# A change to a kernel

A Trainium2 kernel in raw Bass. Each change is traced through the code before it is run; then its result is given, and at the end why.

## The inputs

From the reference program:

~~~python
D_MODEL = 1024
BATCH = 1
SEQ = 256
DEPTH = 2
N_MEM = 256
D_MIX = D_MODEL
CONV_HEADS = 4
CONV_DIM = D_MIX // 4
CONV_WIDTH = 3
REC_HEADS = 4
REC_DIM = D_MIX // 2
REC_HEAD_DIM = REC_DIM // REC_HEADS
REC_EXPAND = 128
REC_FDIM = REC_HEADS * REC_EXPAND
CHUNK = 64
POOL_DIM = D_MIX - CONV_DIM - REC_DIM
POOL_WINDOWS = (2, 4, 8, 16)
POOL_GROUP = POOL_DIM // len(POOL_WINDOWS)
D_IN = 3 * CONV_DIM + 2 * REC_FDIM + 2 * REC_DIM + POOL_DIM
CA_HEADS = 4
CA_HEAD_DIM = D_MODEL // CA_HEADS
D_FF = 2816
ALPHA = (2.0 * DEPTH) ** 0.25
BETA = (8.0 * DEPTH) ** -0.25
LN_EPS = 1e-5
RMS_EPS = 1e-6
DEPTH_2 = 1
PLE_DIM = 256
LRU_WIDTH = D_MODEL
LRU_BLOCKS = 8
LRU_BLOCK = LRU_WIDTH // LRU_BLOCKS
CONV_WIDTH_2 = 4
LRU_C = 8.0
LRU_A_MIN = 0.9
LRU_A_MAX = 0.999
GLA_HEADS = 4
GLA_DK = D_MODEL // 2 // GLA_HEADS
GLA_DV = D_MODEL // GLA_HEADS
GLA_RANK = 16
GLA_TAU = 16.0
GLA_CHUNK = 64
N_EXPERTS = 32
TOP_K = 4
D_FF_2 = D_MODEL
SWIGLU_LIMIT = 7.0
SWIGLU_ALPHA = 1.702
def setup_inputs(seed=0):
    out = dict(first_inputs(seed))
    for name, value in second_inputs(seed + 1).items():
        if name != "x":
            out[name + "_2"] = value
    return out
def setup_inputs(seed=0):
    import zlib
    import numpy as np
    out = dict(_drawn_inputs(seed))
    spreads = {}
    factors = {'rec_norm_g': 4.74,
     'pool_scale': 3.691,
     'ln2_g_2': 8.66,
     'ln2_b_2': 8.146,
     'w_ple_gate_2': 23.656,
     'b_ple_gate_2': 200.0,
     'p_2': 5.97,
     'w_ple_2': 5.932}
    for name, (base, spread) in spreads.items():
        noise = np.random.default_rng([zlib.crc32(name.encode()), seed]).standard_normal(out[name].shape)
        drawn = base * np.exp(spread * noise) if base else spread * noise
        out[name] = __import__('jax').numpy.asarray(drawn.astype(out[name].dtype))
    for name, factor in factors.items():
        out[name] = (out[name] * factor).astype(out[name].dtype)
    return out
~~~

## The kernel

This version passes the check below. Parts that the changes do not touch are left out, as marked.

~~~python
from contextlib import ExitStack, contextmanager
import numpy as np
import concourse.bass as bass
from concourse import mybir
F32 = mybir.dt.float32
F32R = mybir.dt.float32r
U8 = mybir.dt.uint8
ALU = mybir.AluOpType
ACT = mybir.ActivationFunctionType
AX = mybir.AxisListType
P = 128
T = 256
TT = T // P
D = 1024
# ... lines 15 to 29 left out
CAP = 64
# ... lines 31 to 37 left out
Q, K, PR, SU, FQ, FK, AA, AX_, V, Y = 0, 1024, 2048, 3072, 4096, 5120, 6144, 7168, 7680, 9728
MEMT, KT, VM, CC, UP = 11776, 13824, 15872, 17920, 18432
PU, SA, SB, PM, TC = 8704, 18948, 19492, 20036, 20548
XC, XA, R, IG, TH = 11776, 13824, 13824, 15904, 17952
WORK = 20804
HDH, HDL, MEMH = Q, PR, MEMT
WH, XH, XL, ML = 6, 9, 10, 11
LNP = {0: KT, 1: PR, 2: KT, 3: IG, "A": IG, "B": IG}
BDOWN, BUPROWS, ROUTER, BEFORE = 5120, TH + 1024, 20000, 20256
# ... lines 47 to 66 left out
    def __init__(self, book, sem, key, unit=1):
        self.book, self.sem, self.key, self.unit = book, sem, key, unit
        self.n, self.loops = 0, []
    def add(self, name):
        self.n += 1
        assert (self.key, name) not in self.book.place, (self.key, name)
        self.book.place[self.key, name] = (self.n, tuple(self.loops))
        return self.sem
    def at(self, name, plus=0, **iters):
        if self.book.old_place is None:
            return 1
        n, loops = self.book.old_place[self.key, name]
        v = plus + n
        for loop in loops:
            per = self.book.old_per[self.key, loop]
            it = iters[loop] if loop in iters else self.book.iters[loop]
            if per and not (isinstance(it, int) and it == 0):
                v = v + it * per
        return v * self.unit
# ... lines 86 to 100 left out
class Fork:
# ... lines 102 to 104 left out
        self.most = list(self.start)
# ... lines 106 to 119 left out
    def level(self, branch, ln):
        mark = (self.name, "level")
        self.book.place[ln.key, mark + (branch,)] = (ln.n, ())
        if self.book.old_place is not None:
            most = max(self.book.old_place[ln.key, mark + (b,)][0] for b in ("few", "many"))
            if most > ln.n:
                self.eng.wait_ge(ln.sem, ln.n)
                self.eng.sem_inc(ln.sem, most - ln.n)
# ... lines 128 to 150 left out
def program(nc, book, a):
    book.iters = {}
    with ExitStack() as ctx:
# ... lines 154 to 157 left out
        with nc.sbuf_tensor("ring", [P, RING, SLOT], F32) as ring, nc.sbuf_tensor("work", [P, WORK], F32) as work:
# ... lines 159 to 162 left out
        work_halves, at = {}, 0
# ... lines 164 to 170 left out
        hn = sb("hn", [P, TT, D])
        hT = sb("hT", [P, DT, T])
        ident = sb("ident", [P, P])
        ones = sb("ones", [P, P])
# ... lines 175 to 183 left out
        small = sb("small", [P, 64])
        most = sb("most", [P, 1], mybir.dt.int32)
# ... lines 186 to 192 left out
        ps = ctx.enter_context(nc.psum_tensor("ps", [P, 8, 512], F32))
        loaded = [line(f"loaded{s}", 16) for s in range(SPARE + 2)]
        used = [line(f"used{s}") for s in range(SPARE + 2)]
        emptied = [line(f"emptied{b}") for b in range(8)]
        pe_full = line("pe_full")
        act_done = line("act_done")
        dve_done = line("dve_done")
# ... lines 200 to 202 left out
        sel_ready = line("sel_ready")
        h_ready = line("h_ready")
        x_in = [line(f"x_in{t}", 16) for t in range(TT)]
        lnp_in = line("lnp_in", 16)
# ... lines 207 to 217 left out
        def w(off, size, shape=None, **kw):
            v = work[:, off:off + size]
            return v.rearrange(shape, **kw) if shape else v
# ... lines 221 to 281 left out
        def before_ln(tag):
            n, L = tag if len(tag) == 2 else (tag[0], 0)
            return {0: ("x",) if L == 0 else (3, L - 1), 1: (0, L), 2: (1, L), 3: (2, L), "A": (3, LAYERS - 1),
                    "B": ("A",)}[n]
# ... lines 286 to 312 left out
        def _(sp):
            xin = a["x"].rearrange("a (t p) n -> p (a t) n", p=P)
            sp.dma_start(ident[:], a["c_ident"]).then_inc(x_in[0].add("ident"), 16)
            for t in range(TT):
                sp.dma_start(h[:, t, :], xin[:, t, :]).then_inc(x_in[t].add("x"), 16)
            pos, size = [0], [WH]
            def load(name, src, shape, part=P, **kw):
                s = pos[0] % size[0]
                pos[0] += 1
# ... lines 322 to 332 left out
            def load_pair(name, second, src):
                n = pos[0] % len(CELLS)
                pos[0] += 2
# ... lines 336 to 347 left out
                if s == RING:
                    sp.wait_ge(dve_done.sem, dve_done.at(("y", "g", 3)))
                elif s == RING + 2:
# ... lines 351 to 357 stand in the diff
                dst = w(lo - off, 2 * step, "p (s n) -> p s n", s=2)[:, :, off:off + SLOT]
                sp.dma_start(dst, src.rearrange("p (s n) -> p s n", s=2)).then_inc(loaded[s].sem, 16)
            def load_spare(name, second, src):
# ... lines 361 to 367 left out
            def rows(wt, k0, n=2):
                return wt.rearrange("(k p) n -> p k n", p=P)[:, k0:k0 + n, :]
            def ln_params(tag, g, b, i=0):
                at = LNP[tag[0]]
                sp.wait_ge(h_ready.sem, h_ready.at(("h", before_ln(tag))))
                for half, x in enumerate((g, b)):
                    sp.dma_start(w(at + half * D, D), x[i:i + 1, :].to_broadcast([P, D]))\
                        .then_inc(lnp_in.add((tag, half)), 16)
            def params():
# ... lines 377 to 384 left out
                for b, group in enumerate((COLS1, COLS2)):
# ... lines 386 to 496 left out
            sp.dma_start(w(BEFORE, 256), a["c_moe"].rearrange("p a n -> p (a n)")).then_inc(tables.add("before"), 16)
# ... lines 498 to 555 left out
        def _(pe):
# ... lines 557 to 560 left out
            def open_bank(b, name):
                emptied[b].add(name)
                pe.wait_ge(emptied[b].sem, emptied[b].at(name))
            def evacuated(b, name):
                pe.wait_ge(emptied[b].sem, emptied[b].at(name, 1))
# ... lines 566 to 571 left out
            def full(mm, name):
                mm.then_inc(pe_full.add(name), 1)
# ... lines 574 to 624 left out
            def transposes(tag, t, src):
                b = t_bank(tag, t)
                open_bank(b, ("T", tag, t))
                open_bank(b + 1, ("T", tag, t))
                for k in range(DT):
                    if tag != ("x",) and k == 0:
                        pe.wait_ge(dve_done.sem, dve_done.at(("hn half", tag, t)))
                    if tag != ("x",) and k == 4:
                        normed(tag, t)
                    mm = pe.transpose(ps[:, b + k // 4, (k % 4) * P:(k % 4) * P + P], src[:, t, strip(tag, k)],
                                      ident[:])
                full(mm, ("T", tag, t))
            def normed(tag, t):
                pe.wait_ge(dve_done.sem, dve_done.at(("hn", tag, t)))
# ... lines 639 to 700 left out
            def ffn(tag, before, after):
# ... lines 702 to 712 left out
                def hid(c):
                    def lhs(kk, t):
# ... lines 715 to 989 left out
            def w2o_part(j, kk, t, halves_of=(0, 1)):
                s, tok = slot_of[f"w2o{j}"], slice(t * P, t * P + P)
                if j:
                    high, low = out_high(j), ring_halves[s]
                    x_high, x_low = y_high(j)[:, kk, tok], y_low(j)[:, kk, tok]
                    terms = ((x_high, high), (x_low, high), (x_high, low))
                else:
                    terms = ((yT[:, kk, tok], ring[:, s, :]),)
                for half in halves_of:
                    o = kk * D + half * 512
                    for n, (x, wt) in enumerate(terms):
                        mm = pe.matmul(ps[:, acc_bank(after, t) + half, :], x, wt[:, o:o + 512],
# ... lines 1002 to 1010 left out
            after = ("A",)
            y_part(0)
            for t in range(TT):
                open_bank(acc_bank(after, t), "w2o")
                open_bank(acc_bank(after, t) + 1, "w2o")
# ... lines 1016 to 1018 left out
            def w2o_last(t):
                for half in range(2):
                    for kk in range(2):
                        mm = w2o_part(3, kk, t, (half,))
                    if half == 0:
                        full(mm, ("half", after, t))
# ... lines 1025 to 1030 left out
            full(w2o_last(0), ("t0", after))
# ... lines 1032 to 1035 left out
            transposes(after, 0, hn)
            release(w2o_last(1), "w2o3")
            def router(t):
                turned_copied(after, t)
                open_bank(2 * t, ("router", t))
                pe.matmul(ps[:, 2 * t, 0:32], ones[0:1, :], brout[0:1, :], start=True, stop=False)
# ... lines 1042 to 1044 left out
                full(mm, ("router", t))
            def embedding(t, half):
                b = acc_bank(after, t) + half
                open_bank(b, ("ple", t, half))
                for kk in range(2):
                    mm = pe.matmul(ps[:, b, :], w(PTURN + kk * T + t * P, P),
                                   w(V + kk * D + half * 512, 512), start=(kk == 0), stop=(kk == 1))
                full(mm, ("ple", t, half))
            pe.wait_ge(ple_in.sem, ple_in.at("wple"))
            turned_copied(after, 0)
            open_bank(1, "ptok")
            for t in range(TT):
                for kt in range(2):
                    mm = pe.transpose(ps[:, 1, kt * T + t * P:kt * T + t * P + P],
                                      w(PTOK + t * 256 + kt * P, P), ident[:])
# ... lines 1060 to 1092 stand in the diff
                        open_bank(4 + 2 * t + half, "bd")
                        mm = pe.matmul(ps[:, 4 + 2 * t + half, :], group(work, t, half)[:, GT:GT + P],
                                       group(work, t, half)[:, BDOWN:BDOWN + 512], start=True, stop=True)
                full(mm, "bd")
# ... lines 1097 to 1099 left out
            def whole_rows(name, lhs, is_first, is_last, here=False):
                s = slot_of[name] if here else arrived(name)
                for kk in range(2):
                    for t in range(TT):
                        for half in range(2):
                            mm = pe.matmul(ps[:, 4 + 2 * t + half, :], lhs(kk, t),
                                           cell(s)[:, kk * D + half * 512:kk * D + half * 512 + 512],
                                           start=(is_first and kk == 0), stop=(is_last and kk == 1))
                mm.then_inc(used[s].sem, 1)
            def gather_rows(name):
                open_bank(2, name)
                for t in range(TT):
                    for half in range(2):
                        mm = pe.matmul(ps[half * CAP:half * CAP + CAP, 2, :], work[:, GS + t * CAP:GS + t * CAP + CAP],
                                       h[:, t, half * 512:half * 512 + 512], start=(t == 0), stop=(t == TT - 1))
                full(mm, name)
            def combine(name):
                for t in range(TT):
                    for half in range(2):
                        lo = half * CAP
                        mm = pe.matmul(ps[:, 4 + 2 * t + half, :], work[lo:lo + CAP, GGT + t * P:GGT + t * P + P],
                                       work[lo:lo + CAP, YS:YS + 512], start=False, stop=False,
                                       skip_group_check=True)
                        if name == "end few":
                            full(mm, (name, t, half))
                if name != "end few":
# ... lines 1126 to 1132 stand in the diff
                            pe.matmul(ps[:, 4 + 2 * t + half, :], group(work, t, half)[:, GT:GT + P],
                                      group(spare, t, half)[:, 0, 0:512], start=False, stop=False,
                                      skip_group_check=True)
                def gate_up(ph):
                    for x in range(2):
                        open_bank(x, (ph, "gu", x))
                    def gate_up_half(k, x):
                        s = slot_of[weight(ph, "u", k)]
                        for lo, c0 in ((0, 0), (CAP, D)):
                            mm = pe.matmul(ps[lo:lo + CAP, x, :], work[:, XG + k * CAP:XG + k * CAP + CAP],
# ... lines 1143 to 1154 left out
                    for x in range(2):
                        for k in (DT - 2, DT - 1):
# ... lines 1157 to 1161 left out
                            elif k == DT - 1:
                                full(mm, (ph, "gu", 0))
                def combine_last():
                    pe.wait_ge(emptied[3].sem, emptied[3].at((TURN, "y"), 1, few=TURNS - 1))
                    pe.wait_ge(emptied[2].sem, emptied[2].at((TURN, "GT"), 1, few=TURNS - 1))
                    combine((LAST, "back"))
                def rows_turned(name, turned_name):
                    evacuated(2, name)
                    open_bank(0, turned_name)
                    for b in range(4):
                        mm = pe.transpose(ps[:, 0, b * P:b * P + P],
                                          rows_of[:, bass.ds(CH * (b // 2) + b % 2, P, step=2)], ident[:])
                    full(mm, turned_name)
                def turned(ph, x):
                    pe.wait_ge(emptied[x].sem, emptied[x].at((ph, "gu", x), 1))
                    emptied[x].add((ph, "gut", x))
                    for f in range(4):
                        mm = pe.transpose(ps[:, x, f * P:f * P + P],
                                          gut[:, bass.ds(512 * x + f, P, step=4)], ident[:])
                    full(mm, (ph, "gut", x))
                def gates_turned(ph):
                    open_bank(2, (ph, "GT"))
                    if ph == LAST:
                        pe.wait_ge(dve_done.sem, dve_done.at("last gates"))
                    for t in range(TT):
                        mm = pe.transpose(ps[:, 2, t * P:t * P + P], work[:, GG + t * P:GG + t * P + P], ident[:])
                    full(mm, (ph, "GT"))
                def down(ph):
                    open_bank(3, (ph, "y"))
                    for j in range(4):
# ... lines 1192 to 1195 left out
                        for kk in range(2):
                            f = 2 * j + kk
                            for half in range(2):
                                mm = pe.matmul(ps[half * CAP:half * CAP + CAP, 3, :],
                                               work[:, ACTS + f * CAP:ACTS + f * CAP + CAP],
                                               cell(s)[:, kk * D + half * 512:kk * D + half * 512 + 512],
                                               start=(f == 0), stop=(f == DT - 1))
                        mm.then_inc(used[s].sem, 1)
                def expert(ph):
# ... lines 1205 to 1207 left out
                    if ph != LAST:
                        pe.wait_ge(sel_ready.sem, sel_ready.at((ph, "sel")))
# ... lines 1210 to 1224 left out
                pe.wait_ge(dve_done.sem, dve_done.at("rows in"))
# ... lines 1226 to 1234 left out
            def many():
# ... lines 1236 to 1271 left out
                for t in range(TT):
                    for half in range(2):
# ... lines 1274 to 1277 left out
                        full(mm, ("end many", t, half))
                for b in range(4):
                    gate_bias("many", b)
            def gate_bias(branch, b):
# ... lines 1282 to 1284 left out
                mm = pe.matmul(ps[:, b, 0:n], ones[0:1, :], ring[0:1, row, lo:lo + n], start=True, stop=False)
                if b == 4:
                    mm.then_inc(used[row].sem, 1)
            def gate_part(b, j, last_part):
                t, lo, n = PARTS[b]
                s = slot_of[f"pg{j}"]
                for kk in range(2):
                    k, tok, strip_ = 2 * j + kk, slice(t * P, t * P + P), slice(kk * D + lo, kk * D + lo + n)
                    if split_gate(t, j):
                        high, low = ring_halves[GATE_HIGH[j]], ring_halves[s]
                        terms = [(xh, high), (xl, high), (xh, low)]
                    else:
                        terms = [(hT, ring[:, s, :])]
                    for i, (x, wt) in enumerate(terms):
                        mm = pe.matmul(ps[:, b, 0:n], x[:, k, tok], wt[:, strip_], start=False,
                                       stop=(last_part and kk == 1 and i == len(terms) - 1))
                return mm
            def gate_projection(branch):
                last = ("B", branch)
                def last_turn(t):
                    b = t_bank(last, t)
                    for x in range(2):
                        open_bank(b + x, ("T", last, t))
                        if branch == "many":
                            pe.wait_ge(dve_done.sem, dve_done.at(("hn" if x else "hn half", last, t)))
                        for k in range(4):
                            mm = pe.transpose(ps[:, b + x, k * P:k * P + P], hn[:, t, strip(last, 4 * x + k)], ident[:])
                        full(mm, ("T half", last, t, x))
                def turned_part(t, j):
# ... lines 1314 to 1316 left out
                    else:
                        b = t_bank(last, t) + j // 2
                        evacuated(b, ("T", last, t))
# ... lines 1320 to 1324 left out
                for j in (0, 2):
# ... lines 1326 to 1329 left out
                    if j == 0:
                        full(mm, ("pg plain", branch))
# ... lines 1332 to 1338 left out
                full(mm, ("pg", 0, branch))
                split_turned(1)
                for b in (2, 3, 4):
                    for j in (1, 3, 0, 2):
                        if b == 2 and split_gate(1, j):
                            low_made(j)
# ... lines 1345 to 1353 stand in the diff
            n = pe.value_load(most[0:1, 0:1])
            with pe.If(n < CAP + 1):
                few()
# ... lines 1357 to 1363 left out
        def _(act):
            def done(ins, name):
                ins.then_inc(act_done.add(name), 1)
            def mine(name):
                act.wait_ge(act_done.sem, act_done.at(name))
            def copy_out(bank, dst, src=None):
                nc.scalar.copy(dst, ps[:, bank, :] if src is None else src).then_inc(emptied[bank].sem, 1)
            def pe_group(name):
                act.wait_ge(pe_full.sem, pe_full.at(name))
            def bank_empty(b, name):
                act.wait_ge(emptied[b].sem, emptied[b].at(name, 1))
            def high(name):
                s = slot_of[name]
                act.wait_ge(loaded[s].sem, loaded[s].at(name))
                nc.scalar.copy(second_half(high_of(name)[:], name), second_half(ring[:, s, :], name))\
# ... lines 1379 to 1395 left out
            def x_high(tag, t):
# ... lines 1397 to 1400 left out
                done(nc.scalar.copy(xh[:, :, tok], hT[:, :, tok]), ("xhigh", tag, t))
            def root_table():
                nc.scalar.activation(small[:, 61:62], epsc[:, 0:1], ACT.Sqrt)
# ... lines 1404 to 1406 left out
            def ln(tag, gname, i, between=None):
                parts = tail_of(tag)
                for t in range(TT):
# ... lines 1410 to 1414 left out
                    if t == 1 and tag[0] != "A":
                        next_high(parts[1])
                    evac_T(tag, t, gname, i)
                    if tag[0] != "A":
                        x_high(tag, t)
                        next_high(parts[0 if t == 0 else 2])
            def ffn(tag):
# ... lines 1422 to 1457 left out
                for c in range(1, 11):
# ... lines 1459 to 1466 left out
                    if opening and c == 5:
                        pe_group("params")
                        nc.scalar.copy(cols[:, 0:230], ps[:, 0, 0:230])
                        nc.scalar.copy(cols[:, 256:288], ps[:, 0, 256:288]).then_inc(emptied[0].sem, 1)
# ... lines 1471 to 1495 left out
            def mix(L):
# ... lines 1497 to 1523 left out
                act.wait_ge(h_ready.sem, h_ready.at(("h", (0, L))))
# ... lines 1525 to 1625 left out
            nc.scalar.copy(work[0:16, FQ:FQ + T], ps[0:16, 0, 0:T]).then_inc(emptied[0].sem, 1)
# ... lines 1627 to 1656 left out
            act.wait_ge(h_ready.sem, h_ready.at(("h", (3, LAYERS - 1))))
# ... lines 1658 to 1684 left out
            for b in range(4, 8):
                t, half = (b - 4) // 2, b % 2
                copy_out(b, work[:, V + t * D + half * 512:V + t * D + half * 512 + 512])
# ... lines 1688 to 1690 left out
            gob = hn[:].rearrange("p t n -> p (t n)")
# ... lines 1692 to 1719 left out
            def weight_high(j):
                s = slot_of[f"w2o{j}"]
                act.wait_ge(loaded[s].sem, loaded[s].at(f"w2o{j}"))
                done(nc.scalar.copy(out_high(j), ring[:, s, :]), ("out high", j))
            def rounded(j):
                act.wait_ge(dve_done.sem, dve_done.at(("y", "g", 1 if j == 1 else 3)))
                done(nc.scalar.copy(y_high(j), yT[:, 2 * j:2 * j + 2, :]), ("y high", j))
# ... lines 1727 to 1737 left out
            ln(("A",), ("ln1_g_2", "ln1_b_2"), 0, turned_p)
            for t in range(TT):
                act.wait_ge(dve_done.sem, dve_done.at(("rmax", t)))
                done(nc.scalar.activation(work[:, GATES + t * 32:GATES + t * 32 + 32],
                                          work[:, LOGIT + t * 32:LOGIT + t * 32 + 32], ACT.Exp,
                                          bias=small[:, 40 + t:41 + t]), ("rexp", t))
            pe_group("bup")
            nc.scalar.copy(w(BUP, 512, "p (i r) -> p r i", r=4), ps[:, 3, :].rearrange("p (r i) -> p r i", r=4))\
                .then_inc(emptied[3].sem, 1)
            def embedded(t, half):
                pe_group(("ple", t, half))
                copy_out(acc_bank(("A",), t) + half, w(PLE + t * D + half * 512, 512))
# ... lines 1750 to 1758 stand in the diff
                    copy_out(0, w(XG, 512, "p (x b c) -> p b x c", x=2, b=4),
                             ps[:, 0, :].rearrange("p (b x c) -> p b x c", b=4, x=2))
                def expert(ph):
                    pe_group((ph, "gu", 0))
# ... lines 1763 to 1774 left out
                    pe_group((ph, "GT"))
                    nc.scalar.copy(w(GGT, 256), ps[:, 2, 0:256]).then_inc(emptied[2].sem, 1)
                    slot_used(act, weight(ph, "d", 3))
                    copy_out(3, w(YS, 512))
# ... lines 1779 to 1784 stand in the diff
                    for i in range(1, LAST):
                        expert(i)
                expert(LAST)
            def many():
                def expert(ph):
                    for j in range(4):
                        act.wait_ge(emptied[2 * (j % 2)].sem, emptied[2 * (j % 2)].at((ph, "all", "g", j), 1))
# ... lines 1792 to 1797 stand in the diff
                        expert(i)
                expert(LAST)
            def gated(branch):
                last = ("B", branch)
# ... lines 1802 to 1811 left out
                def pg_high(j):
# ... lines 1813 to 1815 left out
                    done(nc.scalar.copy(ring_halves[GATE_HIGH[j]][:], ring[:, s, :]), ("pg high", j, branch))
# ... lines 1817 to 1820 left out
                def turned_high(t):
                    for b in range(2):
                        bank_empty(t_bank(last, t) + b, ("T", last, t))
                    done(nc.scalar.copy(gate_halves(xh, t), gate_halves(hT, t)), ("gate high", t, branch))
# ... lines 1825 to 1834 left out
                nc.scalar.activation(small[:, 62:63], epsc[:, 0:1], ACT.Sigmoid)
                for b, (t, lo, n) in enumerate(PARTS):
                    pe_group(("pg", b if t else 0, branch))
                    done(nc.scalar.activation(w(SGB + t * D + lo, n), ps[:, b, 0:n], ACT.Sigmoid),
                         ("gate", t, lo, branch))
            act.wait_ge(dve_done.sem, dve_done.at("most"))
            fork = Fork(book, act, "experts", [act_done])
            n = act.value_load(most[0:1, 0:1])
            with act.If(n < CAP + 1):
# ... lines 1844 to 1852 left out
        def _(dve):
            v = nc.vector
            links = [0]
            def done(ins, name):
                ins.then_inc(dve_done.add(name), 1)
            def link(ins):
                links[0] += 1
                name = ("link", links[0])
                ins.then_inc(dve_done.add(name), 1)
                dve.wait_ge(dve_done.sem, dve_done.at(name))
            def mine(name):
                dve.wait_ge(dve_done.sem, dve_done.at(name))
            def pe_group(name):
                dve.wait_ge(pe_full.sem, pe_full.at(name))
            def act_event(name):
                dve.wait_ge(act_done.sem, act_done.at(name))
            def bank_empty(b, name, **iters):
                dve.wait_ge(emptied[b].sem, emptied[b].at(name, 1, **iters))
# ... lines 1871 to 1908 left out
            def ln(tag, gname, i, alpha, between=None):
                parts = tail_of(tag)
                dve.wait_ge(h_ready.sem, h_ready.at(("h", before_ln(tag))))
# ... lines 1912 to 2236 left out
            for lv, nm in enumerate(("go2", "go3", "mb0", "mb1", "mb2", "mb3", "ga0"), 2):
# ... lines 2238 to 2246 left out
                if lv == 8:
                    mine("scan")
# ... lines 2249 to 2256 left out
            mine(("mb", 3))
# ... lines 2258 to 2263 left out
            for j in range(2):
                mine(("ga", j))
                times("ma", j)
            for j in range(4):
# ... lines 2268 to 2276 left out
                link(v.tensor_tensor(x, x, hn[:].rearrange("p t n -> p (t n)")[:, 512 * j:512 * j + 512], ALU.mult))
                if j >= 2:
                    mine(("ga", j))
                    times("ma", j)
                mine(("ma", j))
# ... lines 2282 to 2295 left out
            def best(t):
                lg, top, at = w(LOGIT + 32 * t, 32), w(TOP + 16 * t, 8), w(TOP + 16 * t + 8, 8)
                chosen = w(CHOSEN + 32 * t, 32)
                pe_group(("router", t))
                v.tensor_copy(lg, ps[:, 2 * t, 0:32]).then_inc(emptied[2 * t].sem, 1)
                bank_empty(2 * t, ("router", t))
                link(v.max(top, lg))
                done(v.tensor_scalar(small[:, 40 + t:41 + t], w(TOP + 16 * t, 1), -1.0, None, ALU.mult), ("rmax", t))
                link(v.max_index(top_at[:, t, :], top, lg))
                link(v.tensor_copy(at, top_at[:, t, :]))
                link(v.tensor_scalar(chosen, w(IOTA, 32), w(TOP + 16 * t + 8, 1), None, ALU.is_equal))
                for j in range(1, TOPK):
                    ins = v.scalar_tensor_tensor(out=chosen, in0=w(IOTA, 32), scalar=w(TOP + 16 * t + 8 + j, 1),
                                                 in1=chosen, op0=ALU.is_equal, op1=ALU.add)
                    if j < TOPK - 1:
                        link(ins)
                return ins
# ... lines 2313 to 2324 stand in the diff
            link(v.tensor_reduce(small[:, 42:44], w(GATES, 64, "p (t e) -> p t e", t=TT), AX.X, ALU.add))
            link(v.reciprocal(small[:, 42:44], small[:, 42:44]))
            for t in range(TT):
                x = work[:, GATES + 32 * t:GATES + 32 * t + 32]
                ins = v.tensor_scalar(x, x, small[:, 42 + t:43 + t], None, ALU.mult)
# ... lines 2330 to 2342 stand in the diff
                for b in range(4, 8):
# ... lines 2344 to 2359 stand in the diff
                    for t in range(TT):
                        pos, _, gate = of_expert(e, t)
                        ins = v.tensor_scalar(w(GG + t * P, P), w(IOTA, P), pos, gate, ALU.is_equal, ALU.mult)
                    if ph == LAST:
                        done(ins, "last gates")
                    else:
                        select(e + 1, (ph, "sel"))
                    for x in range(2):
                        pe_group((ph, "gut", x))
                        bg, bu = (at_expert(e * 16, BUP + o + 4 * x, 4).rearrange("p (f o) -> p f o", o=1)
                                  .broadcast_to([P, 4, CAP]) for o in (0, 8))
# ... lines 2371 to 2373 left out
                        link(v.tensor_tensor(tiles(gh), gu[:, :, 0:CAP], bg, ALU.add))
                        done(v.tensor_scalar(gh, gh, LIMIT, None, ALU.min), (ph, "gh", x))
                        v.tensor_tensor(tiles(uh), gu[:, :, CAP:P], bu, ALU.add).then_inc(emptied[x].sem, 1)
                        bank_empty(x, (ph, "gut", x))
                        link(v.tensor_scalar(uh, uh, LIMIT, -LIMIT, ALU.min, ALU.max))
                        link(v.scalar_tensor_tensor(out=uh, in0=uh, scalar=1.0, in1=gh, op0=ALU.add, op1=ALU.mult))
# ... lines 2380 to 2386 stand in the diff
                        bank_empty(b, ("ple", 1 - t, half))
                        ins = v.tensor_scalar(ps[:, b, :], h[:, t, half * 512:half * 512 + 512], ALPHA2, None, ALU.mult)
                done(ins, "rows in")
                expert(HEAD, 0)
                with counted(book, dve, "few", TURNS, [dve_done, sel_ready], "e") as e:
                    for i in range(1, LAST):
                        expert(i, e * TURN + i)
                expert(LAST, EXPERTS - 1)
# ... lines 2395 to 2401 stand in the diff
                    gh, uh, sg = (w(o, 512) for o in (GH, UH, SG))
                    if j:
                        mine((ph, "act", j - 1))
                    pe_group((ph, "all", "g", j))
                    for kk in range(2):
                        ins = v.tensor_scalar(gh[:, kk * T:kk * T + T], ps[:, g, kk * T:kk * T + T],
                                              at_expert(e * 16, BUP + 2 * j + kk), LIMIT, ALU.add, ALU.min)
# ... lines 2409 to 2413 left out
                    for kk in range(2):
                        ins = v.tensor_scalar(uh[:, kk * T:kk * T + T], ps[:, g + 1, kk * T:kk * T + T],
                                              at_expert(e * 16, BUP + 8 + 2 * j + kk), LIMIT, ALU.add, ALU.min)
# ... lines 2417 to 2423 left out
                def expert(ph, e):
# ... lines 2425 to 2427 left out
                    for t in range(TT):
                        for half in range(2):
                            b = 4 + 2 * t + half
                            x = hn[:, t, half * 512:half * 512 + 512]
                            v.scalar_tensor_tensor(out=x, in0=ps[:, b, :], scalar=at_expert(e, GATES + 32 * t),
# ... lines 2433 to 2440 left out
            def finish(branch):
                last = ("B", branch)
                def joined(t, half):
# ... lines 2444 to 2446 left out
                    v.scalar_tensor_tensor(out=hn[:, t, c], in0=h[:, t, c], scalar=ALPHA2, in1=ps[:, b, :],
# ... lines 2448 to 2451 left out
                def rows_kept(t):
                    if branch == "many":
                        mine(("hn", last, t))
# ... lines 2455 to 2457 left out
                def statistics(t):
                    for half in range(2):
                        b = 4 + 2 * t + half
                        if branch == "many":
                            dve.wait_ge(emptied[b].sem, emptied[b].at(("T", last, t)))
                            ins = v.bn_stats(stat[:, t, half, :], hn[:, t, half * 512:half * 512 + 512])
# ... lines 2464 to 2525 left out
                for t in range(TT):
                    rows_kept(t)
                    link(v.tensor_tensor(h[:, t, :], hn[:, t, :], ring[:, s, 0:D], ALU.mult))
                    done(v.tensor_tensor(h[:, t, :], h[:, t, :], ring[:, s, D:2 * D], ALU.add), ("h", last, t))
                for t, lo, n in PARTS:
                    mine(("h", last, t))
                    act_event(("gate", t, lo, branch))
                    x = w(SGB + t * D + lo, n)
                    link(v.tensor_tensor(x, x, w(PLE + t * D + lo, n), ALU.mult))
                    y = h[:, t, lo:lo + n]
                    done(v.tensor_tensor(y, y, x, ALU.add), ("out", t, lo, branch))
            dve.wait_ge(h_ready.sem, h_ready.at(("h", ("A",))))
            fork = Fork(book, dve, "experts", [dve_done])
            n = dve.value_load(most[0:1, 0:1])
            with dve.If(n < CAP + 1):
# ... lines 2541 to 2550 left out
        def _(pool):
            g = nc.gpsimd
            def done(ins, name):
                ins.then_inc(pool_done.add(name), 1)
            def link(ins):
                name = ("link", pool_done.n)
                ins.then_inc(pool_done.add(name), 1)
                pool.wait_ge(pool_done.sem, pool_done.at(name))
            def residual(tag):
                at = LNP[tag[0]]
# ... lines 2561 to 2571 stand in the diff
            pool.wait_ge(x_in[1].sem, x_in[1].at("x"))
            pool.sem_inc(h_ready.add(("h", ("x",))), 1)
            pool.wait_ge(dve_done.sem, dve_done.at("zeros"))
            for L in range(LAYERS):
# ... lines 2576 to 2609 left out
            residual(("A",))
GATES4 = 512
LOGIT, CHOSEN, GATES, GT, POS, GS, GG, TOP = 0, 64, 128, 192, 448, 640, 768, 20512
IOTA = BEFORE + P
# ... lines 2614 to 2623 left out
def constants():
# ... lines 2625 to 2633 left out
    return {"c_ident": np.eye(P, dtype=np.float32), "c_mask": mask,
            "c_moe": np.stack([(s < t).astype(np.float32), np.broadcast_to((t % CAP).astype(np.float32), (P, P))], 1),
# ... lines 2636 to 2642 left out
    for _ in range(3):
# ... lines 2644 to 2651 left out
~~~

## The check

Each version is built for the chip and then run in the instruction-level simulator with its race detector on. The run must end, and the outputs must be finite and agree with the reference within bounds. A version can fail by a data race, a semaphore race, a deadlock, NaN or inf, wrong values, a read of memory that it has not written, or a refusal by the build. The simulator fills memory that was never written with NaN and refuses most reads of bytes that still belong to an earlier tile. The race detector takes semaphore waits and drains, with what follows from them, as order. Queue order serves between TensorE's matmuls and transposes, except in the row-tile case below; on another engine it does not order a compute instruction's write after an earlier compute instruction's read, whatever the distance. It also counts as data races, when nothing orders them, two engines on one PSUM bank and 32-partition quadrant, reads included; two matmuls from different row tiles of one tiling mode into one bank and quadrant; and two Pool instructions in which different Q7 cores both read or both write the same 16 partitions, the cores being counted from each operand's start partition. A wait on an engine's compute instruction covers its earlier compute instructions. Most reads of SBUF or PSUM bytes last written under another tensor's name are refused, padding included.

## Change 1, to the kernel above

~~~diff
--- before.py
+++ after.py
@@ -351,7 +351,6 @@
                     slot_used(sp, "w2o3")
                 else:
                     sp.wait_ge(h_ready.sem, h_ready.at(("h", ("A",))))
-                    sp.wait_ge(dve_done.sem, dve_done.at("rows"))
                     sp.wait_ge(pe_full.sem, pe_full.at(("ple", 1, 1)))
                 lo, step = EXTRA[s - RING], EXTRA[s2 - RING] - EXTRA[s - RING]
                 off = max(0, lo + 2 * step - WORK)
@@ -1060,33 +1059,34 @@
             full(mm, "ptok")
             pe.wait_ge(tables.sem, tables.at("all"))
             router(0)
+            transposes(after, 1, hn)
             evacuated(1, "ptok")
             embedding(0, 0)
-            transposes(after, 1, hn)
-            embedding(0, 1)
             router(1)
             open_bank(3, "bup")
             for r in range(4):
                 mm = pe.transpose(ps[:, 3, r * P:r * P + P], work[:, bass.ds(BUPROWS + r, P, step=4)], ident[:])
             full(mm, "bup")
-            embedding(1, 0)
-            open_bank(0, "pos")
-            pe.wait_ge(dve_done.sem, dve_done.at("chosen"))
             chosen = [work[:, CHOSEN + 32 * t:CHOSEN + 32 * t + 32] for t in range(TT)]
             before = w(BEFORE, P)
-            for o, terms in ((64, [(ones[:], chosen[0]), (ones[:], chosen[1])]), (0, [(before, chosen[0])]),
-                             (32, [(ones[:], chosen[0]), (before, chosen[1])])):
-                for i, (lhs, rhs) in enumerate(terms):
-                    mm = pe.matmul(ps[:, 0, o:o + 32], lhs, rhs, start=(i == 0), stop=(i == len(terms) - 1))
-            full(mm, "pos")
-            embedding(1, 1)
-            open_bank(1, "gT")
-            pe.wait_ge(dve_done.sem, dve_done.at("gates"))
-            full(pe.transpose(ps[:, 1, 0:P], w(GATES4, P), ident[:]), "gT")
+            def counts(t):
+                if t == 0:
+                    open_bank(0, "pos")
+                    open_bank(1, "totals")
+                pe.wait_ge(dve_done.sem, dve_done.at(("chosen", t)))
+                terms = ((1, 32, ones[:]), (1, 0, ones[:]), (0, 0, before)) if t == 0 else ((1, 32, ones[:]), (1, 0, before))
+                for b, o, lhs in terms:
+                    mm = pe.matmul(ps[:, b, o:o + 32], lhs, chosen[t], start=((t, b, o) in ((0, 1, 32), (0, 0, 0))),
+                                   stop=(t == 1 or b == 0), skip_group_check=True)
+                full(mm, ("pos", t))
+            counts(0)
+            embedding(0, 1)
+            counts(1)
+            embedding(1, 0)
             def group(tile, t, half):
                 return tile[32 * (2 * t + half):32 * (2 * t + half) + 32]
             def expert_biases():
-                evacuated(1, "gT")
+                evacuated(3, "gT")
                 pe.wait_ge(bias_in.sem, bias_in.at("bdown"))
                 for t in range(TT):
                     for half in range(2):
@@ -1126,7 +1126,7 @@
                     full(mm, name)
             def few():
                 def last_biases():
-                    evacuated(1, "gT")
+                    evacuated(3, "gT")
                     pe.wait_ge(bias_in.sem, bias_in.at("last"))
                     for t in range(TT):
                         for half in range(2):
@@ -1345,9 +1345,12 @@
                         mm = gate_part(b, j, j == 2)
                     full(mm, ("pg", b, branch))
             pe.wait_ge(h_ready.sem, h_ready.at(("h", ("A",))))
-            pe.wait_ge(dve_done.sem, dve_done.at("rows"))
             pe.wait_ge(sel_ready.sem, sel_ready.at("sel0"))
             gather_rows("xg0")
+            embedding(1, 1)
+            open_bank(3, "gT")
+            pe.wait_ge(dve_done.sem, dve_done.at("gates"))
+            full(pe.transpose(ps[:, 3, 0:P], w(GATES4, P), ident[:]), "gT")
             pe.wait_ge(dve_done.sem, dve_done.at("most"))
             lines = emptied + [pe_full]
             fork = Fork(book, pe, "experts", lines)
@@ -1750,9 +1753,10 @@
             embedded(0, 0)
             embedded(0, 1)
             embedded(1, 0)
-            pe_group("gT")
-            nc.scalar.copy(w(GT, P), ps[:, 1, 0:P]).then_inc(emptied[1].sem, 1)
-            embedded(1, 1)
+            def last_embedded():
+                embedded(1, 1)
+                pe_group("gT")
+                nc.scalar.copy(w(GT, P), ps[:, 3, 0:P]).then_inc(emptied[3].sem, 1)
             def few():
                 def columns_back(name):
                     pe_group(name)
@@ -1779,6 +1783,7 @@
                 pe_group("xg0")
                 copy_out(2, rows_of)
                 columns_back("xgt0")
+                last_embedded()
                 act.wait_ge(bias_in.sem, bias_in.at("bdown"))
                 expert(HEAD)
                 with counted(book, act, "few", TURNS, [act_done], "e"):
@@ -1792,6 +1797,7 @@
                         done(nc.scalar.activation(w(SG, 512), w(GH, 512), ACT.Sigmoid, scale=SIG_ALPHA), (ph, "sg", j))
                 pe_group("xg0")
                 act.sem_inc(emptied[2].sem, 1)
+                last_embedded()
                 expert(HEAD)
                 with counted(book, act, "many", TURNS, [act_done], "e"):
                     for i in range(1, LAST):
@@ -2313,12 +2319,36 @@
             def first_half():
                 dve.wait_ge(tables.sem, tables.at("all"))
             ln(("A",), ("ln1_g_2", "ln1_b_2"), 0, ALPHA2, first_half)
-            link(best(0))
-            mine(("hn", ("A",), 1))
-            dve.wait_ge(lnp_in.sem, lnp_in.at((("A",), 1)))
-            done(v.tensor_tensor(h[:, 1, :], hn[:, 1, :], w(LNP["A"], D), ALU.mult), "scaled")
-            done(best(1), "chosen")
-            mine("chosen")
+            done(best(0), ("chosen", 0))
+            done(best(1), ("chosen", 1))
+            def at_expert(i, at, n=1):
+                return work[:, bass.ds(i + at, n)] if not isinstance(i, int) else work[:, at + i:at + i + n]
+            def of_expert(i, o):
+                return [at_expert(i, at + 32 * o) for at in (POS, CHOSEN, GATES)]
+            def select_rows(i, t):
+                pos, chosen, _ = of_expert(i, t)
+                return v.tensor_scalar(w(GS + t * CAP, CAP), w(IOTA, CAP), pos, chosen, ALU.is_equal, ALU.mult)
+            def select(i, name):
+                for t in range(TT):
+                    ins = select_rows(i, t)
+                ins.then_inc(sel_ready.add(name), 1)
+            def counted_rows(t):
+                pe_group(("pos", t))
+                ins = v.tensor_copy(w(POS + 32 * t, 32), ps[:, t, 0:32])
+                if t == 0:
+                    ins.then_inc(emptied[0].sem, 1)
+                    bank_empty(0, "pos")
+                else:
+                    link(ins)
+            counted_rows(0)
+            mine(("chosen", 0))
+            select_rows(0, 0)
+            counted_rows(1)
+            mine(("chosen", 1))
+            select_rows(0, 1).then_inc(sel_ready.add("sel0"), 1)
+            v.tensor_reduce(small[:, 44:45], ps[:, 1, 32:64], AX.X, ALU.max).then_inc(emptied[1].sem, 1)
+            bank_empty(1, "totals")
+            done(v.tensor_copy(most[:], small[:, 44:45]), "most")
             for t in range(TT):
                 act_event(("rexp", t))
             link(v.tensor_tensor(w(GATES, 64), w(GATES, 64), w(CHOSEN, 64), ALU.mult))
@@ -2330,13 +2360,6 @@
             link(ins)
             done(v.tensor_copy(w(GATES4, P, "p (t h e) -> p t h e", t=TT, h=2),
                                w(GATES, 64, "p (t h e) -> p t h e", t=TT, h=1).broadcast_to([P, TT, 2, 32])), "gates")
-            mine("scaled")
-            done(v.tensor_tensor(h[:, 1, :], h[:, 1, :], w(LNP["A"] + D, D), ALU.add), "rows")
-            pe_group("pos")
-            link(v.tensor_reduce(small[:, 44:45], ps[:, 0, 64:96], AX.X, ALU.max))
-            done(v.tensor_copy(most[:], small[:, 44:45]), "most")
-            v.tensor_copy(w(POS, 64), ps[:, 0, 0:64]).then_inc(emptied[0].sem, 1)
-            bank_empty(0, "pos")
             mine("gates")
             bank_empty(3, "bup")
             def biases_out():
@@ -2344,16 +2367,6 @@
                     t, half = (b - 4) // 2, b % 2
                     v.tensor_copy(hn[:, t, half * 512:half * 512 + 512], ps[:, b, :]).then_inc(emptied[b].sem, 1)
                 link(v.memset(small[:, 63:64], 0.0))
-            def at_expert(i, at, n=1):
-                return work[:, bass.ds(i + at, n)] if not isinstance(i, int) else work[:, at + i:at + i + n]
-            def of_expert(i, o):
-                return [at_expert(i, at + 32 * o) for at in (POS, CHOSEN, GATES)]
-            def select(i, name):
-                for t in range(TT):
-                    pos, chosen, _ = of_expert(i, t)
-                    ins = v.tensor_scalar(w(GS + t * CAP, CAP), w(IOTA, CAP), pos, chosen, ALU.is_equal, ALU.mult)
-                ins.then_inc(sel_ready.add(name), 1)
-            select(0, "sel0")
             def few():
                 def expert(ph, e):
                     dve.wait_ge(pe_full.sem, pe_full.at((ph, "gut", 0), -1))
@@ -2380,7 +2393,7 @@
                         dve.wait_ge(act_done.sem, act_done.at((ph, "sig", x)))
                         done(v.tensor_tensor(w(ACTS + 256 * x, 256), uh, w(SG + 256 * x, 256), ALU.mult),
                              (ph, "acts", x))
-                mine("rows")
+                dve.wait_ge(h_ready.sem, h_ready.at(("h", ("A",))))
                 for t in range(TT):
                     for half in range(2):
                         b = 4 + 2 * t + half
@@ -2395,7 +2408,6 @@
             def many():
                 pe_group("bd")
                 dve.wait_ge(h_ready.sem, h_ready.at(("h", ("A",))))
-                mine("rows")
                 biases_out()
                 def swish(ph, e, j):
                     g = 2 * (j % 2)
@@ -2561,11 +2573,11 @@
                 pool.wait_ge(lnp_in.sem, lnp_in.at((tag, 1)))
                 if tag[0] not in ("A", "B"):
                     pool.wait_ge(dve_done.sem, dve_done.at(("xlow", tag, 1)))
-                for t in range(1 if tag[0] == "A" else TT):
+                for t in range(TT):
                     pool.wait_ge(dve_done.sem, dve_done.at(("hn", tag, t)))
                     link(g.tensor_tensor(h[:, t, :], hn[:, t, :], w(at, D), ALU.mult))
                     ins = g.tensor_tensor(h[:, t, :], h[:, t, :], w(at + D, D), ALU.add)
-                    if t == 1 or tag[0] == "A":
+                    if t == 1:
                         ins.then_inc(h_ready.add(("h", tag)), 1)
                 pool.wait_ge(h_ready.sem, h_ready.at(("h", tag)))
             pool.wait_ge(x_in[0].sem, x_in[0].at("x"))
~~~

### Trace

1. Hunks in order.
- SP: the extra-cell load loses its wait on `"rows"`.
- PE: `transposes(after, 1, hn)` moves before `embedding(0, 0)`. Counts split into `counts(0)`/`counts(1)` on banks 0 and 1. `gT` goes to bank 3.
- PE: both bias helpers wait `evacuated(3, "gT")`.
- PE tail: the gather loses its `"rows"` wait, then `embedding(1, 1)` and `gT` follow it.
- ACT: `last_embedded()` is put in both branches, after `xg0`.
- DVE: `("chosen", t)`, `counted_rows`, `select_rows` and an earlier `most`; `"scaled"` and `"rows"` are gone. `few` waits `h_ready`; `many` drops `mine("rows")`.
- Pool: `residual` does both t for tag A.

2. Pool. For A the loop now runs t=0, 1 and increments `h_ready` only at t==1. That is one increment, as before with `range(1)`. Each t waits `("hn", tag, t)`, and DVE's use of h for that t comes before it makes hn. The in-place second operation follows a `link`. Only the t=1 add carries `h_ready`, and the `link` of t=1 and that increment cover the t=0 add. Parameters at IG are read by Pool alone, and the extra-cell load waits `h_ready` at A. This is sound.

3. Readers of h[:,1]. The gather on PE waits `h_ready`. `few` on DVE waits `h_ready` at A, and `many` keeps that same wait. Each former `mine("rows")` has a replacement that covers both rows.

4. Accumulation bits in bank 1. t=0: `(1, 32, ones)` has start=True, which clears the whole bank's bits and writes columns 32..63. `(1, 0, ones)` has start=False over clear bits, so it overwrites columns 0..31. `(0, 0, before)` has start=True in bank 0. t=1: both matmuls have start=False over set bits, so they add. Results:
- bank 0 columns 0..31 = before·c0;
- bank 1 columns 0..31 = ones·c0 + before·c1;
- bank 1 columns 32..63 = ones·(c0+c1).

These are the old three values. `embedding(0, 1)` in between could spoil this only by a start in bank 1. DVE pairs bank 4+2t+half with `("ple", 1 - t, half)`, so ple(0,1) is bank 7. The Trainium skill's PSUM page says only the written bank's bits are cleared, so bank 1 is safe.

5. Bank counts. Bank 0: `router` 0, then `"pos"`, emptied once by `counted_rows(0)`. Bank 1: `ptok`, then `"totals"`, emptied once by the `tensor_reduce`. The earlier copy of bank 1 is `link`ed before it, so one increment covers both reads. Bank 3: `bup` and then `gT`, each emptied by one ACT copy. `open_bank(3, "gT")` waits for the `bup` evacuation. No two engines meet in a bank: `counts(1)` writes bank 1 while DVE may read bank 0, and DVE reads bank 1 only after `("pos", 1)`.

6. DVE chain. `best` links all but its last instruction, which now carries `("chosen", t)`. `best(1)` uses TOP+16, CHOSEN+32 and `top_at[:, 1]`, separate bytes. `counted_rows(0)` writes POS 448..479 and waits on `bank_empty(0, "pos")`, which completes the copy. `mine(("chosen", 0))` comes before `select_rows(0, 0)`. `counted_rows(1)` writes 480..511, linked. `select_rows(0, 1)` increments `sel0`, and a wait on it covers the first half at GS 640..703. `small[:, 44:45]` is read after `bank_empty(1, "totals")`. DVE's own `value_load(most...)` comes after `mine("gates")`, later than `"most"`. The gates product reads both CHOSEN halves after `mine(("chosen", 1))`. Each new read has its writer and a wait.

7. Does the PE order now deadlock? `transposes(after, 1)` waits on `hn` from DVE's `ln`, which needs nothing from `embedding(0, 0)`. `counts(0)` waits chosen 0, from `best(0)`, which needs `router(0)`, already issued. `counts(1)` needs `router(1)`, already issued. The gather needs `sel0`, from pos 1, and bank 2 emptied by `best(1)`. `embedding(1, 1)` needs bank 5 free from the earlier join. `gT` needs `gates`, which needs both `rexp` events; ACT issues those before waiting on `bup`. No cycle appears.

8. ACT in the branches. PE reaches ple(1,1) and gT before its fork, so `last_embedded` waits on nothing inside the fork. In `few`, though, ACT first waits `xgt0`. DVE's "rows in" needs bank 5 emptied through `("ple", 1, 1)`, thus ACT past `xgt0`. PE waits "rows in" in `few`. If that wait preceded `rows_turned("xg0", "xgt0")`, it would hang. The call site is in omitted lines; the printed lines show no such order. In `many`, `last_embedded` follows only `xg0`. PE's `bd` then finds gT and bank 5, and DVE waits on `bd`, so it is closed.

9. SP's dropped wait. `"rows"` also covered DVE's router work. ple(1,1) now comes after the gather, after PE waited `sel0` and `h_ready`; its completion implies both selects and both `best` calls. DVE work left after `sel0` touches PSUM, `small`, `most`, GATES 128..191 and GATES4 512..639. The wait for ple(1,1) still protects V. SP holding on it blocks nothing the gather needs in printed code.

10. Late ple(1,1): which writers were ordered behind it only through `xg0`? ACT in `few` does `copy_out(2, rows_of)` after `xg0`, and that no longer implies ple(1,1) has read PTURN and V. Should `rows_of` overlap V+1536..2047 or the PTURN strip, this is a race. Neither `rows_of` nor PTURN's address is printed, so it stays open. The following `columns_back` waits `xgt0`, which PE issues after ple(1,1) in its queue, so XG is safe. DVE's "rows in" waits the ple evacuations.

11. GT and PLE. ACT writes GT 192..319 after `gT`; bias matmuls wait `evacuated(3, "gT")` in both helpers. PLE is read at finish after a `gate` event, later on ACT than `last_embedded`. Both close.

12. Names. `"rows"`, `"scaled"` and plain `"chosen"` have no remaining printed user; a stale one would stop the build in `at`. Omitted lines cannot be judged.

13. Weighing. No fault is shown on printed lines. The riskiest access is the `rows_of` copy beside the late `embedding(1, 1)`, whose addresses are hidden. The riskiest shown one is the shared bank 1 accumulation, closed by the single start at `(0, 1, 32)`. Forecast: the version should pass, with the hidden overlap, and a race from it, as the main doubt.

Verdict before the run: it passes the check (chance of passing: 75 in 100).

### Result

The version passed the check. It also gave the right result on a Trainium2 chip.

## Why change 1 passed

A near version failed with a data race:

~~~text
PsumBankConflict: PSUM bank conflict (core 0): PE WRITE(ps) and the earlier DVE READ(ps) both use PSUM bank 0, partitions 0-31, and nothing orders them: the earlier instruction is DVE instruction #1056 and engine PE is only synchronized with DVE instructions through #1055.
Prior Instruction I-15929 : DVE TensorCopy wait:S[pe_full]>=155 out=[dt.float32@work_set+448:[[20804, 128], [1, 32]]] in=[dt.float32@ps_set:[[4096, 128], [1, 32]]]  update:S[dve_done]++1
[cut]
~~~

From that version to this one:

~~~diff
--- before.py
+++ after.py
@@ -1073,9 +1073,10 @@
                 if t == 0:
                     open_bank(0, "pos")
+                    open_bank(1, "totals")
                 pe.wait_ge(dve_done.sem, dve_done.at(("chosen", t)))
-                terms = ((64, ones[:]), (32, ones[:]), (0, before)) if t == 0 else ((64, ones[:]), (32, before))
-                for o, lhs in terms:
-                    mm = pe.matmul(ps[:, 0, o:o + 32], lhs, chosen[t], start=((t, o) == (0, 64)), stop=(o == 0 or t == 1),
-                                   skip_group_check=True)
+                terms = ((1, 32, ones[:]), (1, 0, ones[:]), (0, 0, before)) if t == 0 else ((1, 32, ones[:]), (1, 0, before))
+                for b, o, lhs in terms:
+                    mm = pe.matmul(ps[:, b, o:o + 32], lhs, chosen[t], start=((t, b, o) in ((0, 1, 32), (0, 0, 0))),
+                                   stop=(t == 1 or b == 0), skip_group_check=True)
                 full(mm, ("pos", t))
             counts(0)
@@ -2334,5 +2335,10 @@
             def counted_rows(t):
                 pe_group(("pos", t))
-                link(v.tensor_copy(w(POS + 32 * t, 32), ps[:, 0, 32 * t:32 * t + 32]))
+                ins = v.tensor_copy(w(POS + 32 * t, 32), ps[:, t, 0:32])
+                if t == 0:
+                    ins.then_inc(emptied[0].sem, 1)
+                    bank_empty(0, "pos")
+                else:
+                    link(ins)
             counted_rows(0)
             mine(("chosen", 0))
@@ -2341,6 +2347,6 @@
             mine(("chosen", 1))
             select_rows(0, 1).then_inc(sel_ready.add("sel0"), 1)
-            v.tensor_reduce(small[:, 44:45], ps[:, 0, 64:96], AX.X, ALU.max).then_inc(emptied[0].sem, 1)
-            bank_empty(0, "pos")
+            v.tensor_reduce(small[:, 44:45], ps[:, 1, 32:64], AX.X, ALU.max).then_inc(emptied[1].sem, 1)
+            bank_empty(1, "totals")
             done(v.tensor_copy(most[:], small[:, 44:45]), "most")
             for t in range(TT):
~~~

The easiest place to break was the split count. PE issues `counts(1)` without waiting for DVE's copy of the first count, because `("chosen", 1)` precedes `counted_rows(0)` on DVE. The version is right because `counts(1)` writes only bank 1, while that copy reads `ps[:, t, 0:32]` with t=0, bank 0. Bank 1 is read only after `pe_group(("pos", 1))`. Later PE use of either bank waits on `emptied[0]` or `emptied[1]`, incremented by DVE's last read of that bank.

The near version kept all counts in bank 0. Its message names the DVE TensorCopy to work+448 (POS), which is `counted_rows(0)`, and a PE write to bank 0 with sync only through #1055, one short of #1056. The PE instruction is not named; likely it is a matmul of `counts(1)`. Disjoint columns did not help: the PSUM page says a collision goes by bank and quadrant, not by address. That rule, from the skill page and the message, decides the case.

The sums survive the move. In bank 1 only the first matmul, `(0, 1, 32)`, has start=True; columns 0..31 then overwrite over clear bits, and t=1 adds to both ranges.

The trace in hindsight. The forecast was right. Step 5 decided it: `counts(1)` writes bank 1 while DVE may read bank 0. Step 4 closed the accumulation bits. Step 6 is false in "`best` links all but its last instruction": the `("rmax", t)` `tensor_scalar` uses `done` with no wait, and the first `tensor_copy` uses `bank_empty`. Step 9 is false in its list of what DVE touches after `sel0`: the gates product also reads CHOSEN 64..127. Step 10 is false in giving only "V+1536..2047": with half=1, kk=0 also reads V+512..1023. Its open race between `rows_of` and the late `embedding(1, 1)` rested on left-out addresses; the pass shows that the detector reported none. The same holds for the hang left open in step 8. Step 2's claim that DVE's use of h precedes hn also rested on left-out lines.

To carry over. When one PSUM result is split into parts so that another engine can read the first part early, check that later matmuls write a different bank or a different 32-partition quadrant, not just different columns, unless a wait on the read precedes them. Then recheck which matmul clears the written bits in each bank.
